# A change to a kernel

A Trainium2 kernel in raw Bass. Each change is traced through the code before it is run; then its result is given, and at the end why.

## The inputs

From the reference program:

~~~python
D_MODEL = 2048
BATCH = 1
SEQ = 256
DEPTH = 1
MLSTM_HEADS = 8
MLSTM_QK_DIM = D_MODEL // 16
MLSTM_V_DIM = D_MODEL // 8
MLSTM_QK_WIDTH = MLSTM_HEADS * MLSTM_QK_DIM
MLSTM_WIDTH = MLSTM_HEADS * MLSTM_V_DIM
CHUNK = 128
CONV_WIDTH = D_MODEL
CONV_K = 3
D_FF = ((8 * D_MODEL // 3 + 255) // 256) * 256
EPS = 1e-6
IN_SIZES = (MLSTM_QK_WIDTH, MLSTM_QK_WIDTH, MLSTM_WIDTH, MLSTM_WIDTH,
            MLSTM_HEADS, MLSTM_HEADS,
            CONV_WIDTH, CONV_WIDTH, CONV_WIDTH,
            D_MODEL, D_MODEL)
IN_WIDTH = sum(IN_SIZES)
kernel_name = "hybrid_mlstm_shortconv_gated_block"
_drawn_inputs = setup_inputs
def setup_inputs(seed: int = 0) -> dict:
    key = jax.random.key(seed)
    ks = jax.random.split(key, 16)
    f32 = jnp.float32
    nrm = lambda k, shape, scale: (jax.random.normal(k, shape, f32) * scale).astype(f32)
    x = jax.random.normal(ks[0], (BATCH, SEQ, D_MODEL), f32)
    norm_mix = 1.0 + nrm(ks[1], (DEPTH, D_MODEL), 0.02)
    w_in = nrm(ks[2], (DEPTH, D_MODEL, IN_WIDTH), D_MODEL ** -0.5)
    b_igate = nrm(ks[3], (DEPTH, MLSTM_HEADS), 0.1)
    b_fgate = (jnp.linspace(3.0, 6.0, MLSTM_HEADS, dtype=f32)[None, :]
               + nrm(ks[4], (DEPTH, MLSTM_HEADS), 0.1))
    conv_w = nrm(ks[5], (DEPTH, CONV_K, CONV_WIDTH), CONV_K ** -0.5)
    mh_norm = 1.0 + nrm(ks[6], (DEPTH, MLSTM_WIDTH), 0.02)
    w_branch_a = nrm(ks[7], (DEPTH, MLSTM_WIDTH, D_MODEL), MLSTM_WIDTH ** -0.5)
    w_branch_b = nrm(ks[8], (DEPTH, CONV_WIDTH, D_MODEL), CONV_WIDTH ** -0.5)
    w_out = nrm(ks[9], (DEPTH, D_MODEL, D_MODEL), D_MODEL ** -0.5)
    norm_ffn = 1.0 + nrm(ks[10], (DEPTH, D_MODEL), 0.02)
    w_gate = nrm(ks[11], (DEPTH, D_MODEL, D_FF), D_MODEL ** -0.5)
    w_up = nrm(ks[12], (DEPTH, D_MODEL, D_FF), D_MODEL ** -0.5)
    w_down = nrm(ks[13], (DEPTH, D_FF, D_MODEL), D_FF ** -0.5)
    norm_final = 1.0 + nrm(ks[14], (D_MODEL,), 0.02)
    return {"x": x, "norm_mix": norm_mix, "w_in": w_in, "b_igate": b_igate, "b_fgate": b_fgate,
            "conv_w": conv_w, "mh_norm": mh_norm, "w_branch_a": w_branch_a,
            "w_branch_b": w_branch_b, "w_out": w_out, "norm_ffn": norm_ffn,
            "w_gate": w_gate, "w_up": w_up, "w_down": w_down, "norm_final": norm_final}
def setup_inputs(seed=0):
    import zlib
    import numpy as np
    out = dict(_drawn_inputs(seed))
    spreads = {}
    factors = {'b_igate': 64.0, 'mh_norm': 8.0, 'norm_ffn': 4.4, 'norm_final': 7.775}
    for name, (base, spread) in spreads.items():
        noise = np.random.default_rng([zlib.crc32(name.encode()), seed]).standard_normal(out[name].shape)
        drawn = base * np.exp(spread * noise) if base else spread * noise
        out[name] = __import__('jax').numpy.asarray(drawn.astype(out[name].dtype))
    for name, factor in factors.items():
        out[name] = (out[name] * factor).astype(out[name].dtype)
    return out
~~~

## The kernel

This version passes the check below. Parts that the changes do not touch are left out, as marked.

~~~python
from contextlib import ExitStack
import numpy as np
import concourse.bass as bass
from concourse import mybir
ALU = mybir.AluOpType
ACT = mybir.ActivationFunctionType
AX = mybir.AxisListType
F32 = mybir.dt.float32
F32R = mybir.dt.float32r
P = 128
COLS = 512
RAW_SLOTS = 4
SPLIT_SLOTS = 2
KB = 4
MASKED = -1e30
EVEN = 112
STEPS = "SsSsSsSs"
PAIR_OF = (0, 2, 1, 3, 4, 6, 5, 7)
LAST_S = 6
PLAIN_OF = (2, 2)
FRONT_S = (((2, 4, 6),) * 3 + ((4, 6),) + ((2, 4, 6),) * 2 + ((4, 6),) * 2 + ((2, 4, 6),) * 4 + ((4, 6),) * 4)
FRONT = 3
FRONT_BANKS = [{n: at + k for at, names in ((p % 2 * 4, ("P2", "Q3", "Q4", "E")),
                                            (4 - p % 2 * 4, ("P1", "P6", "P7", "Q5")))
                for k, n in enumerate(names)} for p in range(len(FRONT_S))]
FORM_STEPS_X = (2, 4, 6)
FIRST_BANKS = ((4, 5), (6, 7))
# ... lines 28 to 34 stand in the diff
    main, other = (0, 4) if odd else (4, 0)
    names = ("P2", "Q5", "Q3", "Q4")
    others = ("P1", "P6", "P7", "FREE")
    return {n: main + k for k, n in enumerate(names)} | {n: other + k for k, n in enumerate(others)}
def starts(turn):
    return isinstance(turn, int) and turn == 0
class Chunk:
    def __init__(self, at, turn=0, stride=0):
        self.at, self.turn, self.stride = at, turn, stride
    def count(self, more):
        return self.at + more + self.turn * self.stride
    def landed(self, other=0):
        return 16 * ((self.at - other) // RAW_SLOTS + 1) + self.turn * (16 * self.stride // RAW_SLOTS)
    def next(self):
        return Chunk(self.at + 1, self.turn, self.stride)
    @property
    def raw(self):
        return self.at % RAW_SLOTS
    @property
    def split(self):
        return self.at % SPLIT_SLOTS
def hybrid_block(nc, x, x_tiles, gains, w_in, w_gates, b_gates, conv_w, w_branch_a, w_branch_b,
                 w_out, w_gate, w_up, w_down, norm_final, out):
    _, SEQ, D = x.shape
    H = b_gates.shape[0]
    DK, DV = D // 16, D // 8
    CHUNK = 128
    RT = SEQ // P
    KC = D // P
    F = w_gate.shape[2]
    FC = F // P
    NB = D // COLS
    FB = F // COLS
# ... lines 68 to 70 left out
    assert RT == 2 and CHUNK == P and DK == P and KC == 16 and NB == 4 and TAPS == 3
# ... lines 72 to 84 left out
    G_DOWN = G_FFN + 2 * FB * BC
# ... lines 86 to 99 left out
    with ExitStack() as ctx:
        BASE = -(-nc.sbuf_base // 64) * 64
        CH = KB * COLS * 4
        AT = KC * SEQ * 4
        RING = BASE
        R1 = RING + (RAW_SLOTS + 2 * SPLIT_SLOTS) * CH
        R2 = R1 + 2 * AT
        R3 = R2 + 2 * AT
        Z = R3 + 2 * AT
        def at(name, shape, dt, offset):
            return nc.alloc_sbuf_tensor_at(name, shape, dt, offset=offset)
# ... lines 111 to 113 left out
        xT_hi, xT_lo = at("xT_hi", [P, KC, SEQ], F32R, R1), at("xT_lo", [P, KC, SEQ], F32R, R1 + AT)
# ... lines 115 to 132 left out
        s = R1
# ... lines 134 to 144 left out
        assert s + 8192 <= R2 + AT and FC * SEQ * 4 == 2 * AT + 12288
# ... lines 146 to 186 left out
        c_cx = [at(f"c_cx{b}", [P, RT, COLS], F32, o) for b, o in enumerate((R2 + 8192, R2 + AT + 12288))]
        nat_of, cb_of = [nat, nat, nat, cb], [cb, cb, cb2, cb3]
        last_tap = at("last_tap", [P, COLS], F32, R3 + 30720)
        taps_of = [taps] * TURNS + [taps[0:2] + [last_tap]] * (NB - TURNS)
        gate_a = [late1, late2, nat, cb2]
        gate_b = [cb, cb3] + [at(f"gate_b{n}", [P, RT, COLS], F32, o) for n, o in ((2, R3 + 12288), (3, R3 + AT + 12288))]
        assert VX + 24576 <= 2 * AT + 12288
        c_pair = [[c_x[:, 0], c_x[:, 1]]] * FRONT + [[t[:] for t in c] for c in (
            (cb2, cb3), (nat, cb), c_cx, (nat, cb2), (cb, cb3), gate_a[0:2], gate_a[2:4], gate_b[0:2], gate_b[2:4])]
        y_t = (at("y_t_hi", [P, 3 * COLS], F32R, R1), at("y_t_lo", [P, 3 * COLS], F32R, R1 + 6144),
               at("y_t_raw", [P, 3, COLS], F32, R1 + 12288))
        y_forms_at = (at("y_form_hi", [P, 2, 4, P], F32R, R1 + 18432), at("y_form_lo", [P, 2, 4, P], F32R, R1 + 22528))
        cu_pick, cu_form_raw = at("cu_pick", [P, 2, 2, SEQ], F32, R1), at("cu_form_raw", [P, 2, 4, P], F32, R1 + 6144)
        hm_pick, hm_form_raw = at("hm_pick", [P, 2, 2, SEQ], F32, Z), at("hm_form_raw", [P, 2, 4, P], F32, Z + 4096)
        c_b = [[at(f"c_b{n}{b}", [P, RT, COLS], F32, o) for b, o in enumerate(offsets)]
               for n, offsets in enumerate(((R3 + AT, R3 + AT + 4096), (Z, Z + VX // 2)))]
        c_a = [at(f"c_a{b}", [P, RT, COLS], F32, R2 + AT + 4096 * b) for b in range(2)]
        y_b = gate_b[0:2] + [at(f"y_b{n}", [P, RT, COLS], F32, R2 + AT + 4096 * n) for n in (2, 3)]
        GATES_AT = FRONT + 3
        GATED = GATES_AT + 6
        c_pair += [[t[:] for t in c] for c in (*c_b, c_a, c_a)]
        t_pair = [(t_hi_x, t_lo_x, t_raw_x)] * FRONT + [late_t] * 9 + [y_t] * 4
        form_pair = [(x_form_hi, x_form_lo)] * FRONT + [late_forms] * 9 + [y_forms_at] * 4
        tile_pair = [(xT_hi, xT_lo)] * GATED + [(cuT_hi, cuT_lo)] * 2 + [(hmT_hi, hmT_lo)] * 2
        mT_hi = at("mT_hi", [P, KC, SEQ], F32R, R2)
        mT_lo = at("mT_lo", [P, 3 * KB, SEQ], F32R, Z)
        mT_lo_end = at("mT_lo_end", [P, KB, SEQ], F32R, R1 + 34 * P * 4)
# ... lines 214 to 228 stand in the diff
        ident = at("ident", [P, P], F32, s)
        causal = at("causal", [P, P], F32, s + 512)
        vecT = at("vecT", [P, 96], F32, s + 1024)
        ones = at("ones", [64, P], F32R, s + 1408)
        cols = at("cols", [P, 6, H], F32, s + 1920)
        head_cols = at("head_cols", [P, 2, 6], F32, s + 2112)
        gate_bias = at("gate_bias", [H, 2], F32, s + 2176)
        half = at("half", [P, 2 * H], F32, s + 2208)
        ss = at("ss", [P, 2 * H], F32, s + 2272)
        rstd = at("rstd", [P, 2 * H], F32, s + 2336)
        ss1 = at("ss1", [P, RT, NB], F32, s + 2400)
        ssx = at("ssx", [P, 2, RT], F32, s + 2432)
        r_x = at("r_x", [P, 2, RT], F32, s + 2464)
        den = at("den", [P, 4], F32, s + 2496)
        sums = at("sums", [P, RT], F32, s + 2528)
        pick = at("pick", [64, H], F32, s + 2560)
        ss_y = at("ss_y", [P, RT, NB + 1], F32, s + 2592)
        assert s + 2632 <= nc.sbuf_usable_end, (s + 2632, nc.sbuf_usable_end)
        A_IN, WK, INT, EMC = 0, 2, 3, 4
        V_MIX, V_MH, V_FN, V_END = 0, KC, 2 * KC, 3 * KC
        ps = ctx.enter_context(nc.psum_tensor("ps", [P, 8, COLS], F32))
        def sem(name):
            return ctx.enter_context(nc.semaphore(name))
        second_landed, second_hi, first_lo = sem("second_landed"), sem("second_hi"), sem("first_lo")
        raw_landed = [sem(f"raw_landed{n}") for n in range(RAW_SLOTS)]
        first_landed, half_hi = [sem(f"first_landed{u}") for u in range(2)], sem("half_hi")
        hi_split, lo_split = sem("hi_split"), sem("lo_split")
        hi_used, lo_used = sem("hi_used"), sem("lo_used")
# ... lines 257 to 260 left out
        x_again, final_landed, stored = sem("x_again"), sem("final_landed"), [sem("stored0"), sem("stored1")]
# ... lines 262 to 290 left out
        down_form_step, down_form_hi_done, down_form_lo_done = (sem("down_form_step"), sem("down_form_hi_done"),
                                                                sem("down_form_lo_done"))
        extra_out = sem("extra_out")
        x_picked, x_form_step, x_form_hi_done, x_form_lo_done = (sem("x_picked"), sem("x_form_step"),
                                                                 sem("x_form_hi_done"), sem("x_form_lo_done"))
        late_form_step, y_form_step = sem("late_form_step"), sem("y_form_step")
        xp1_out, x_extra, x_main = sem("xp1_out"), sem("x_extra"), sem("x_main")
        down_done, y_sum, y_squared, y_total = sem("down_done"), sem("y_sum"), sem("y_squared"), sem("y_total")
        eps_set, y_rstd, y_gained = sem("eps_set"), sem("y_rstd"), sem("y_gained")
        y_left, y_right, stored_left = sem("y_left"), sem("y_right"), sem("stored_left")
        block = ctx.enter_context(nc.Block())
        GRP_HM, GRP_M, GRP_F = 0, NB, 2 * NB
        HI_HM, HI_M = 0, NB * KB
        S_TURNS = STEPS.count("S")
        S_BEFORE = [STEPS[:j].count("S") for j in range(2 * BC)]
        T_STEPS = 3
        FORM_STEPS = (0, 5, 10)
        FIRST_S = STEPS.index("S")
        FORM_AT = (0, 12, 24)
        F_BLOCKS = NB - 1
        FRONT_AT = ((G_QK + 2 * BC, G_V, G_V + 2 * BC) +
                    tuple(G_CONV + 3 * TURNS * BC + 2 * BC * n for n in range(3)) + tuple(G_O + 2 * BC * n for n in range(6)) +
                    tuple(G_Y + 2 * BC * n for n in range(4)))
        PAIRS = len(FRONT_AT)
        T_FRONT = sum(len(s) for s in FRONT_S)
        X_EXTRA = X_MAIN = 4
        def front_turns(p, j):
            return sum(len(s) for s in FRONT_S[:p]) + FRONT_S[p].index(j)
        def front_s_before(p, j):
# ... lines 320 to 338 stand in the diff
        @block.sync
        def _(sp):
            def load(chunk, source, ks=KB):
                if not (isinstance(chunk.turn, int) and chunk.count(0) < RAW_SLOTS):
                    sp.wait_ge(lo_split, chunk.count(1 - RAW_SLOTS))
                dst = w_raw[:, chunk.raw, :]
                if len(source.shape) == 3:
                    dst = dst.rearrange("p (k n) -> p k n", k=ks)
                sp.dma_start(dst, source).then_inc(raw_landed[chunk.raw], 16)
            def load_block(at_chunk, turn, stride, w, col):
                for q in range(BC):
                    load(Chunk(at_chunk + q, turn, stride), w[:, q * KB:(q + 1) * KB, bass.ds(col, COLS)])
            def load_xT(j):
                sp.dma_start(xT_raw[:, 2 * j:2 * j + 2, :], x_tiles[:, 2 * j:2 * j + 2, :]).then_inc(xT_landed[j], 16)
            sp.dma_start(vecT[:, 0:V_END], gains).then_inc(gains_landed, 16)
            load_xT(0)
            sp.dma_start(w_raw[:, 0, CH // 8:CH // 4], w_in_k[:, 1, C_QK:C_QK + 2 * COLS]).then_inc(raw_landed[0], 16)
            for j in range(1, 2 * BC):
                load_xT(j)
                if j == 1:
                    for k in range(2):
                        sp.dma_start(w_raw[:, 1, k * CH // 8:(k + 1) * CH // 8],
                                     w_in_k[:, 2 + k, C_QK:C_QK + 2 * COLS]).then_inc((second_landed, raw_landed[1])[k], 16)
                else:
                    load(Chunk(G_QK + j), w_in_k[:, 2 * j:2 * j + 2, C_QK:C_QK + 2 * COLS], 2)
                if j == RAW_SLOTS - 1:
                    sp.dma_start(wg_raw[:], w_gates).then_inc(wg_landed, 16)
# ... lines 366 to 386 left out
                for n, c in enumerate((C_CB, C_CC, C_CX)):
                    load_block(G_CONV + (3 * i + n) * BC, 0, 0, w_in_k, c + i * COLS)
                load_taps(i)
            for n, c in enumerate((C_CB, C_CC, C_CX)):
                load_x_pair(FRONT + n, c + 2 * COLS)
                if n == 1:
                    load_taps(TURNS)
            for n, c in enumerate((C_O, C_O + 2 * COLS, C_GA, C_GA + 2 * COLS, C_GB, C_GB + 2 * COLS)):
                load_x_pair(GATES_AT + n, c)
            for n, (w, c) in enumerate(((w_b_k, 0), (w_b_k, 2 * COLS), (w_a_k, 0), (w_a_k, 2 * COLS))):
                load_x_pair(GATED + n, c, w)
            load_block(G_OUT, 0, 0, w_out_k, 0)
            load(Chunk(G_OUT + BC), w_out_k[:, 0:KB, COLS:2 * COLS])
            sp.wait_ge(m_done, NB)
            sp.dma_start(x1[:], x_rows).then_inc(x_again, 16)
            for q in range(1, BC):
                load(Chunk(G_OUT + BC + q), w_out_k[:, q * KB:(q + 1) * KB, COLS:2 * COLS])
            with sp.Fori(2, NB) as i:
                load_block(G_OUT, i, BC, w_out_k, i * COLS)
            halves = lambda w: w.rearrange("p (h k) n -> p h k n", h=2)
            raw_units = w_raw[:].rearrange("p s (h u n) -> p s h u n", h=2, u=2)
            def load_pair(i):
                for j in range(2 * BC):
                    c = Chunk(G_FFN + j, i, 2 * BC)
                    sp.wait_ge(lo_split, c.count(1 - RAW_SLOTS))
                    for u, w in ((1, w_gate_k), (0, w_up_k)):
                        sp.dma_start(raw_units[:, c.raw, :, u, :],
# ... lines 414 to 420 stand in the diff
                             w_down_k[:, k:k + 2, col:col + 2 * COLS]).then_inc(raw_landed[chunk.raw], 16)
            with sp.Fori(0, FB) as i:
                load_pair(i)
            for c in range(2 * DN):
                load_down(c)
                if c == DN + 9:
                    sp.wait_ge(lo_used, G_DOWN + DN + 4)
                    sp.dma_start(g_final[:],
                                 norm_final.rearrange("(a n) -> a n", a=1).to_broadcast([P, D])).then_inc(
                                     final_landed, 16)
            for r in range(RT):
                for n in range(NB // 2):
                    c = (NB // 2 + n) * COLS
                    if r == 0:
                        sp.wait_ge(y_left, n + 1)
                        sp.dma_start(out_rows[:, r, n * COLS:(n + 1) * COLS],
                                     y[:, r, n * COLS:(n + 1) * COLS]).then_inc(stored[0], 16)
                    sp.wait_ge(y_right, r * (NB // 2) + n + 1)
                    sp.dma_start(out_rows[:, r, c:c + COLS], y[:, r, c:c + COLS]).then_inc(stored[r], 16)
            sp.wait_ge(stored[0], 16 * NB)
            sp.wait_ge(stored[1], 16 * NB // 2)
            sp.wait_ge(stored_left, 16)
        @block.gpsimd
        def _(pool):
            pool.memset(ident[:], 0.0).then_inc(setup, 1)
            pool.memset(causal[:], 0.0).then_inc(setup, 1)
            pool.wait_ge(setup, 2)
# ... lines 448 to 479 left out
            pool.wait_ge(cols_ready, 1)
            stage(0)
            pool.wait_ge(act_out, A_CONV)
            pool.memset(late1[0:1, 0, :], 0.0).then_inc(late_zero, 1)
            pool.memset(late2[0:2, 0, :], 0.0).then_inc(late_zero, 1)
            with pool.Fori(1, NB) as i:
                stage(i)
            def late_x_forms():
                steps = lambda t: t[:].bitcast(F32).rearrange("p (g k) t -> p g k t", g=4)[:, 1:4, 0:2, :]
                nc.gpsimd.tensor_tensor(out=late_pick[:], in0=steps(xT_hi), in1=steps(xT_lo),
                                        op=ALU.add).then_inc(late_form_step, 1)
                pool.wait_ge(late_form_step, 1)
                for n in range(2):
                    nc.gpsimd.tensor_tensor(out=late_form_raw[:, :, n, :], in0=late_pick[:, :, 0, n * P:(n + 1) * P],
                                            in1=late_pick[:, :, n, P:2 * P] if n else late_pick[:, :, 0, P:2 * P],
                                            op=ALU.subtract).then_inc(late_form_step, 1)
                pool.wait_ge(late_form_step, 3)
                nc.gpsimd.tensor_tensor(out=late_form_raw[:, :, 2, :], in0=late_form_raw[:, :, 1, :],
                                        in1=late_pick[:, :, 0, 0:P], op=ALU.subtract).then_inc(late_form_step, 1)
                pool.wait_ge(late_form_step, 4)
                nc.gpsimd.tensor_tensor(out=late_form_raw[:, :, 3, :], in0=late_form_raw[:, :, 2, :],
                                        in1=late_pick[:, :, 1, 0:P], op=ALU.add).then_inc(late_form_step, 1)
            pool.wait_ge(staged, 2 * NB)
            late_x_forms()
            pool.wait_ge(h_squared, RT * H)
            rstd_of(h_mean, ss[:], ss[:], rstd[:], 1, DV, h_rstd)
# ... lines 506 to 512 stand in the diff
                    pool.wait_ge(act_out_of, 2 * FB - 2)
                if d >= 2:
                    pool.wait_ge(down_form_lo_done, d - 1)
                nc.gpsimd.tensor_tensor(out=raw[:, 0:2, :], in0=actT[:, k, :].rearrange("p (a t) -> p a t", a=2),
                                        in1=actT[:, k:k + 2, P:2 * P], op=ALU.subtract).then_inc(down_form_step, 1)
                pool.wait_ge(down_form_step, 3 * d + 1)
                nc.gpsimd.tensor_tensor(out=raw[:, 2, :], in0=raw[:, 1, :], in1=actT[:, k, 0:P],
                                        op=ALU.subtract).then_inc(down_form_step, 1)
                pool.wait_ge(down_form_step, 3 * d + 2)
                nc.gpsimd.tensor_tensor(out=raw[:, 3, :], in0=raw[:, 2, :], in1=actT[:, k + 1, 0:P],
                                        op=ALU.add).then_inc(down_form_step, 1)
            for d in range(ND):
                down_forms(d)
            for r in range(RT):
                pool.wait_ge(y_total, r + 1)
                nc.gpsimd.tensor_tensor(out=r_x[:, 0, r:r + 1], in0=sums[:, r:r + 1], in1=half[:, 0:1],
                                        op=ALU.pow).then_inc(y_rstd, 1)
        @block.scalar
        def _(act):
            copy = lambda o, i, **kw: nc.scalar.activation(o, i, ACT.Copy, **kw)
            def split(chunk, landed=None):
                if landed is None:
                    act.wait_ge(raw_landed[chunk.raw], chunk.landed(2 * FB * BC if chunk.at >= G_DOWN else 0))
                else:
                    act.wait_ge(*landed)
                if not (isinstance(chunk.turn, int) and chunk.count(0) < SPLIT_SLOTS):
# ... lines 539 to 784 left out
            def pair_split(j, i):
# ... lines 786 to 789 left out
                before = T_FRONT + S_BEFORE[j] + i * S_TURNS
# ... lines 791 to 797 left out
            def first_split(i):
                before = T_FRONT + S_BEFORE[FIRST_S] + i * S_TURNS
# ... lines 800 to 849 left out
                banks = pair_banks(odd)
                for j in range(2 * BC):
                    if j == LAST_S + 1:
                        if not last:
                            first_split(i + 1)
                        act.wait_ge(lo_used, Chunk(G_FFN + LAST_S, i, 2 * BC).count(1))
                        if not first:
                            act.wait_ge(dve_out, V_FFN + i)
                        if first:
                            act.wait_ge(x1_rstd, 1)
                        copy(c_gate[:, 0, :], ps[:, banks["P1"], :]).then_inc(p1_out, 1)
                    if j < 2 * BC - 1:
                        pair_split(j + 1, i)
                    elif last:
                        split(Chunk(G_DOWN))
                        stage(0)
                    else:
                        pair_split(FIRST_S, i + 1)
                    if not first and j == 0:
                        silu(i - 1, 0)
                        silu(i - 1, 1)
                    if not first and j in (5, 6):
                        act_taken(i - 1, j - 5, banks["FREE"])
                    if first and j in (1, 2):
                        f_high(NB - 1, NB, 2, j - 1)
                    if first and j == 2:
                        forms_high(1, form_raw1, FORM_AT[1], FORM_AT[2] - FORM_AT[1])
# ... lines 877 to 890 stand in the diff
                    act.wait_ge(t_step, turns * T_STEPS + T_STEPS)
                    act.wait_ge(lo_used, s_chunk_before(c).count(1))
                    copy(t_hi[:], t_raw[:].rearrange("p u n -> p (u n)")).then_inc(t_hi_done, 1)
                split(chunk)
                stage(c)
            def squares(r, n, at_sum):
                act.wait_ge(y_sum, at_sum)
                nc.scalar.activation(sq_y[:, n % 2], x1[:, r, n * COLS:(n + 1) * COLS], ACT.Square,
                                     scale=float(D) ** -0.5, accum_out=ss_y[:, r, n:n + 1]).then_inc(y_squared, 1)
            def scaled(r, n):
                part = y[:, r, n * COLS:(n + 1) * COLS]
                copy(part, part, scale=r_x[:, 0, r:r + 1]).then_inc(y_left, 1)
            ffn_turn(0, False)
            with act.Fori(0, FB // 2 - 1) as i:
                ffn_turn(i * 2 + 1, True)
                ffn_turn(i * 2 + 2, False)
            ffn_turn(FB - 2, True)
            ffn_turn(FB - 1, False, last=True)
            for c in range(2 * DN):
                g, s = c // DN, c % DN
                if c + 1 < 2 * DN:
                    down_split(c + 1)
                if s == D_LAST + 1:
                    act.wait_ge(lo_used, down_chunk(c).count(0))
                    if g > 0:
                        act.wait_ge(extra_out, g * EXTRA_STEPS)
                    copy(c_gate[:, 0, :], ps[:, DOWN_BANKS[g]["P1"], :]).then_inc(p1_out, 1)
                if c == 0:
                    for r in range(RT):
                        silu(FB - 1, r)
                if c == 2:
                    for h in range(2):
                        act_taken(FB - 1, h, DOWN_BANKS[0][("P7", "Q5")[h]])
                if g == 1 and s in (10, 11):
                    r = s - 10
                    if r == 0:
                        act.wait_ge(lo_used, down_chunk(c).count(0))
# ... lines 928 to 947 left out
        def _(dve):
# ... lines 949 to 1157 left out
            def head_step(step):
# ... lines 1159 to 1173 left out
                STEPS = 7
# ... lines 1175 to 1346 left out
            def pair_split(j, i):
# ... lines 1348 to 1351 left out
                before = T_FRONT + S_BEFORE[j] + i * S_TURNS
# ... lines 1353 to 1359 left out
            def weight_sums(j, i):
                c = Chunk(G_FFN + j, i, 2 * BC)
                before = T_FRONT + S_BEFORE[j] + i * S_TURNS
# ... lines 1363 to 1366 left out
            def down_sums(c):
                chunk = down_chunk(c)
                dve.wait_ge(raw_landed[chunk.raw], chunk.landed(2 * FB * BC))
# ... lines 1370 to 1378 left out
            def forms(g, raw, plain):
                a, b = f_raw[g], f_raw[g + 2]
                sums = KB - plain
                at_s, at_p = slice(0, sums), slice(sums, KB)
                s1, s2, s4 = (raw[:, KB + plain + k * sums:KB + plain + (k + 1) * sums, :] for k in range(3))
                top, low = slice(0, P), slice(P, 2 * P)
                if sums:
                    V.tensor_tensor(s1, a[:, at_s, low], b[:, at_s, low], ALU.subtract).then_inc(form_step, 1)
                V.tensor_tensor(raw[:, 0:KB, :], a[:, :, top], a[:, :, low], ALU.subtract).then_inc(form_step, 1)
                if sums:
                    dve.wait_ge(form_step, FORM_STEPS[g] + 1)
                    V.tensor_tensor(s2, s1, a[:, at_s, top], ALU.subtract).then_inc(form_step, 1)
                V.tensor_tensor(raw[:, KB:KB + plain, :], b[:, at_p, top], b[:, at_p, low],
                                ALU.subtract).then_inc(form_step, 1)
                if sums:
                    dve.wait_ge(form_step, FORM_STEPS[g] + 3)
                    V.tensor_tensor(s4, s2, b[:, at_s, top], ALU.add).then_inc(form_step, 1)
# ... lines 1396 to 1403 left out
            for n in range(NB):
                for q in range(BC):
# ... lines 1406 to 1419 left out
                    if n == NB - 1 and q == 1:
                        forms(0, form_raw0, PLAIN_OF[0])
# ... lines 1422 to 1436 left out
            def ffn_turn(i, odd, last=False):
                first = starts(i)
                banks = pair_banks(odd)
                for j in range(2 * BC):
# ... lines 1441 to 1455 left out
                    if first and j == 2:
                        f_low(NB - 1, NB, 2, 1)
                        forms(1, form_raw1, PLAIN_OF[1])
# ... lines 1459 to 1463 left out
                        pair_split(j + 1, i)
                    elif last:
                        stage(0)
                        split(Chunk(G_DOWN))
                    if first and j == 0:
                        dve.wait_ge(x1_squared, RT * NB)
                        V.tensor_reduce(sums[:], ss1[:], axis=AX.X, op=ALU.add).then_inc(x1_summed, 1)
                    if first and j == 1:
                        f_low(NB - 1, NB, 2, 0)
                    if not first and j == 3:
                        swiglu(i - 1)
                def add(n, out, name, in1, op):
                    if n < 4:
                        dve.wait_ge(bank_done, i * 3 + n)
                    else:
                        dve.wait_ge(lo_used, Chunk(G_FFN + 2 * BC - 1, i, 2 * BC).count(1))
                    V.tensor_tensor(out, ps[:, banks[name], :], in1, op).then_inc(c_step, 1)
                add(1, c_gate[:, 0, :], "P2", c_gate[:, 0, :], ALU.add)
                if not last:
                    pair_split(FIRST_S, i + 1)
                dve.wait_ge(u_step, i * 2 + 2)
                add(2, c_up[:, 0, :], "Q5", c_up[:, 0, :], ALU.subtract)
                add(2, c_up[:, 1, :], "Q5", c_gate[:, 1, :], ALU.subtract)
                dve.wait_ge(c_step, i * 5 + 2)
                add(3, c_up[:, 0, :], "Q3", c_up[:, 0, :], ALU.add)
                add(4, c_gate[:, 1, :], "Q4", c_gate[:, 1, :], ALU.add)
            def stage(c):
# ... lines 1491 to 1504 stand in the diff
                    dve.wait_ge(t_hi_done, down_turns(c) + 1)
                    V.tensor_tensor(t_lo[:], t_raw[:].rearrange("p u n -> p (u n)"), t_hi[:].bitcast(F32),
                                    ALU.subtract).then_inc(t_lo_done, 1)
                split(down_chunk(c))
            block_of = lambda t, r, n: t[:, r, n * COLS:(n + 1) * COLS]
            def take_extra(g, part):
                banks = DOWN_BANKS[g]
                first, second = 2 * g, 2 * g + 1
                done = g * EXTRA_STEPS
                bank = lambda name: ps[:, banks[name], :]
                if part == 0:
                    dve.wait_ge(lo_used, down_chunk(g * DN + D_LAST).count(1))
                    dve.wait_ge(act_turned, 2 * FB)
                    for r in range(RT):
                        V.tensor_tensor(block_of(x1, r, first), bank("Q5"), block_of(x1, r, first),
                                        ALU.add).then_inc(extra_out, 1)
                elif part == 1:
                    dve.wait_ge(p1_out, FB + g + 1)
                    V.tensor_tensor(c_up[:, 0, :], bank("P6"), c_gate[:, 0, :], ALU.add).then_inc(extra_out, 1)
                    dve.wait_ge(extra_out, done + 3)
                    V.tensor_tensor(c_gate[:, 1, :], bank("P7"), c_up[:, 0, :], ALU.add).then_inc(extra_out, 1)
                else:
                    dve.wait_ge(extra_out, done + 4)
                    V.tensor_tensor(block_of(x1, 0, second), block_of(x1, 0, second), c_gate[:, 0, :],
                                    ALU.add).then_inc(extra_out, 1)
                    V.tensor_tensor(block_of(x1, 0, first), block_of(x1, 0, first), c_up[:, 0, :],
# ... lines 1531 to 1541 left out
            with dve.Fori(0, FB // 2 - 1) as i:
                ffn_turn(i * 2 + 1, True)
                ffn_turn(i * 2 + 2, False)
            ffn_turn(FB - 2, True)
            ffn_turn(FB - 1, False, last=True)
            for c in range(2 * DN):
                g, s = c // DN, c % DN
                if is_down_s(c + 2):
                    down_sums(c + 2)
                if c + 1 < 2 * DN:
                    down_split(c + 1)
                if c == 0:
                    swiglu(FB - 1)
                if D_LAST < s <= D_LAST + 3:
                    take_extra(g, s - D_LAST - 1)
                if c == DN:
                    dve.wait_ge(lo_used, down_chunk(c).count(0))
# ... lines 1559 to 1561 left out
                if g == 1 and s in (14, 17):
                    r = (14, 17).index(s)
# ... lines 1564 to 1591 left out
        def _(pe):
# ... lines 1593 to 1636 left out
            E_SUMS = (("P1", "A11", 1), ("P6", "S2", 0), ("P7", "D1", 5), ("P2", "A12", 3), ("Q5", "S1", 4),
                      ("Q3", "S4", 2), ("Q4", "A22", 6))
            E_PLAIN = (("P2", "A11", 1), ("P2", "A12", 3), ("Q3", "A11", 0), ("Q3", "A12", 2),
                       ("Q4", "A21", 1), ("Q4", "A22", 3), ("E", "A21", 0), ("E", "A22", 2))
            EXTRA = ("P1", "P6", "P7", "Q5")
            def front_step(p, j):
# ... lines 1643 to 1645 left out
                def tile(part, name):
# ... lines 1647 to 1649 left out
                    n = ("D1", "S1", "S2", "S4").index(name)
                    return form_pair[p][part][:, FORM_STEPS_X.index(j) - (p >= GATED), n, :]
# ... lines 1652 to 1659 left out
                begun = set()
                for name, t, u in parts:
                    begins = name not in begun and j == (s_steps[0] if name in EXTRA else 0)
                    begun.add(name)
# ... lines 1664 to 1667 left out
                for n, (name, t, u) in enumerate(parts):
                    ends = (j == (s_steps[-1] if name in EXTRA else 2 * BC - 1) and
# ... lines 1670 to 1878 left out
            def tile_of(part, c, name):
                f, form = ((fT_hi, form_hi), (fT_lo, form_lo))[part]
# ... lines 1881 to 1887 left out
                n = FORM_AT[g] + {"D1": k, "D2": KB + p_at, "S1": KB + plain + s_at,
                                  "S2": KB + plain + sums + s_at, "S4": KB + plain + 2 * sums + s_at}[name]
                return form[:, n, :] if n < FORMS else (more_hi, more_lo)[part][:, n - FORMS, :]
            SUMS = (("P1", "A11", 1), ("P6", "S2", 0), ("P7", "D1", 5), ("P2", "A12", 3), ("Q5", "S1", 4),
                    ("Q3", "S4", 2), ("Q4", "A22", 6))
            PLAIN = (("P2", "A11", 1), ("P2", "A12", 3), ("Q5", "A21", 0), ("Q5", "A22", 2),
                     ("Q3", "D1", 0), ("Q3", "D2", 2), ("Q4", "A21", 1), ("Q4", "A22", 3))
            def first_step(c, parts, extra, high, low, i, turns):
# ... lines 1896 to 1898 left out
                for part in own:
                    high(part)
                pe.wait_ge(t_hi_done, turns)
                for part in of_sums:
                    high(part)
# ... lines 1904 to 1909 left out
                for part, added in zip(late, (1, 3, 4)):
# ... lines 1911 to 1914 left out
                    last = high(part)
# ... lines 1916 to 1919 left out
            def pair_step(j, i, odd):
# ... lines 1921 to 1930 left out
                def high(part):
                    name, tile, u = part
                    T.matmul(ps[:, banks[name], :], tile_of(0, k, tile), moving(0, u),
                             start=begins(name) and part is own(name)[0], stop=False)
                    return T.matmul(ps[:, banks[name], :], tile_of(1, k, tile), moving(0, u), start=False, stop=False)
# ... lines 1936 to 1940 left out
                turns = T_FRONT + S_BEFORE[j] + i * S_TURNS + 1
                if j == FIRST_S:
                    first_step(c, parts, extra, high, low, i, turns)
# ... lines 1944 to 1946 left out
                if j == 2 * BC - 1:
                    pe.wait_ge(lo_split, c.count(1))
                    for name in dict.fromkeys(p[0] for p in parts):
                        for part in own(name):
                            last = high(part)
# ... lines 1952 to 1957 left out
                for part in parts:
                    last = high(part)
# ... lines 1960 to 1965 left out
                first = starts(i)
                free = pair_banks(odd)["FREE"]
                for j in range(2 * BC):
                    if first and j == 0:
                        pe.wait_ge(dve_out, V_FFN - 1)
                        pe.wait_ge(f_lo_done, F_BLOCKS)
                        pe.wait_ge(form_lo_done, 1)
                    if first and j == KB:
                        pe.wait_ge(f_lo_done, F_BLOCKS + 2)
                        pe.wait_ge(form_lo_done, 2)
                    if not first and j == 0:
                        pe.wait_ge(u_step, i * 2)
                    pair_step(j, i, odd)
                    if first and j in (0, 1):
                        pe.wait_ge(dve_out, V_FFN)
                        pe.wait_ge(f_raw_done, F_BLOCKS + j)
                        turn_half(x1[:, :, (NB - 1) * COLS:NB * COLS], j, free, f_turned)
                    if not first and j in (4, 5):
                        turn_act(i - 1, j - 4, free)
            ffn_turn(0, False)
            with pe.Fori(0, FB // 2) as i:
                ffn_turn(i * 2 + 1, True)
                ffn_turn(i * 2 + 2, False)
            def down_operands(c):
                chunk = down_chunk(c)
                banks = DOWN_BANKS[c // DN]
                def tile(part, name):
# ... lines 1993 to 2000 stand in the diff
                    return (t_hi, t_lo)[half][:, (u - 4) * COLS:(u - 3) * COLS]
                def high(part, start=False):
                    name, t, u = part
                    T.matmul(ps[:, banks[name], :], tile(0, t), moving(0, u), start=start, stop=False)
                    return T.matmul(ps[:, banks[name], :], tile(1, t), moving(0, u), start=False, stop=False)
                def low(part, stop=False):
                    name, t, u = part
                    return T.matmul(ps[:, banks[name], :], tile(0, t), moving(1, u), start=False, stop=stop)
                return high, low
            def down(c):
                g, s = c // DN, c % DN
                chunk = down_chunk(c)
                high, low = down_operands(c)
                parts = E_SUMS if is_down_s(c) else E_PLAIN
# ... lines 2015 to 2026 stand in the diff
                for n, part in enumerate(parts):
                    name = part[0]
                    ends = s == (D_LAST if name in EXTRA else DN - 1)
                    last = low(part, ends and name not in [p[0] for p in parts[n + 1:]])
                last.then_inc(lo_used, 1)
            for c in range(2 * DN - 2):
# ... lines 2033 to 2043 stand in the diff
                    pe.wait_ge(dve_out, V_FFN + FB)
                    for h in range(2):
                        turn_half(c_up, h, DOWN_BANKS[0][("P7", "Q5")[h]], act_turned)
            for r in range(RT):
                own = E_PLAIN[4 * r:4 * r + 4]
                for c in (2 * DN - 2, 2 * DN - 1):
                    chunk = down_chunk(c)
                    high, low = down_operands(c)
                    if r == 0:
                        pe.wait_ge(hi_split, chunk.count(1))
                        pe.wait_ge(a_lo_staged, c + 1)
                    if c < 2 * DN - 1:
                        for part in own:
                            high(part)
                        if r == 0:
                            pe.wait_ge(lo_split, chunk.count(1))
                        for part in own:
                            low(part)
                        continue
                    for b in range(2):
                        for part in own[2 * b:2 * b + 2]:
                            high(part)
                        if r == 0 and b == 0:
                            pe.wait_ge(lo_split, chunk.count(1))
                        low(own[2 * b])
                        low(own[2 * b + 1], stop=True).then_inc(down_done, 1)
_INS = ["x", "x_tiles", "gains", "w_in", "w_gates", "b_gates", "conv_w", "w_branch_a", "w_branch_b",
# ... lines 2071 to 2095 left out
~~~

## The check

Each version is built for the chip and then run in the instruction-level simulator with its race detector on. The run must end, and the outputs must be finite and agree with the reference within bounds. A version can fail by a data race, a semaphore race, a deadlock, NaN or inf, wrong values, a read of memory that it has not written, or a refusal by the build. The simulator fills memory that was never written with NaN and refuses most reads of bytes that still belong to an earlier tile.

## Change 1, to the kernel above

~~~diff
--- before.py
+++ after.py
@@ -28,7 +28,8 @@
 CONV_BANKS = (4, 6, 0)
 TURNS = 2
 HEAD_STEPS = 6
-DOWN_S = (3, 6, 8, 11, 13, 16, 18)
+DOWN_S = ((3, 6, 9, 12, 15, 18), (3, 5, 7, 9, 11, 13, 15, 18))
+DOWN_FORMS = DOWN_S[0] + (1, 4)
 DOWN_BANKS = [{n: at + k for at, names in ((4 * g, ("P2", "Q3", "Q4", "E")), (4 - 4 * g, ("P1", "P6", "P7", "Q5")))
                for k, n in enumerate(names)} for g in range(2)]
 def pair_banks(odd):
@@ -214,15 +215,15 @@
         sq_x1 = at("sq_x1", [P, COLS], F32, LATE + AT)
         form_raw1 = at("form_raw1", [P, 12, P], F32, LATE)
         a_hi, a_lo = at("a_hi", [P, 2, 2, SEQ], F32R, LATE_F), at("a_lo", [P, 2, 2, SEQ], F32R, LATE_F + AT)
-        ND = len(DOWN_S)
+        ND = len(DOWN_FORMS)
         down_form_hi, down_form_lo = ([at(f"down_form_{n}{d}", [P, 4, P], F32R, LATE_F + h * AT + 4096 + 2048 * d if d < 6
-                                          else R1 + 4096 + 2048 * h) for d in range(ND)]
+                                          else R1 + 4096 * (d - 5) + 2048 * h) for d in range(ND)]
                                       for h, n in enumerate(["hi", "lo"]))
         down_form_raw = at("down_form_raw", [P, 2, 4, P], F32, R1)
-        assert ND <= 7
+        assert len(DOWN_S[1]) == ND == 8
         g_final = at("g_final", [P, D], F32, LATE)
         y = at("y", [P, RT, D], F32, LATE + D * 4)
-        sq_y = at("sq_y", [P, 2, COLS], F32, R1)
+        sq_y = at("sq_y", [P, 2, COLS], F32, R1 + 12288)
         CONST = Z + 2 * AT + 12288
         assert s + 2 * 1056 <= CONST, (s, CONST)
         s = CONST
@@ -320,19 +321,26 @@
             d = FRONT_S[p].index(j)
             return Chunk(FRONT_AT[p] + FRONT_S[p][d - 1] if d else FRONT_AT[p - 1] + FRONT_S[p - 1][-1])
         DN = FC // 2
-        D_LAST = DOWN_S[-1]
+        D_LAST = DOWN_S[0][-1]
+        rest = [[k for k in range(DN) if k not in forms] for forms in (DOWN_S[0], DOWN_FORMS)]
+        DOWN_K = [[DOWN_FORMS[at_s.index(s)] if s in at_s else left.pop(0) for s in range(DN)]
+                  for at_s, left in zip(DOWN_S, rest)]
         EXTRA_STEPS, MAIN_STEPS = 8, 4
         def down_chunk(c):
             return Chunk(G_DOWN + c)
         def is_down_s(c):
-            return c < 2 * DN and c % DN in DOWN_S
+            return c < 2 * DN and c % DN in DOWN_S[c // DN]
+        def down_form(c):
+            return DOWN_S[c // DN].index(c % DN)
+        def forms_new(c):
+            return c < DN or down_form(c) >= len(DOWN_S[0])
         def down_turns(c):
-            return T_FRONT + S_TURNS * FB + c // DN * ND + DOWN_S.index(c % DN)
+            return T_FRONT + S_TURNS * FB + c // DN * len(DOWN_S[0]) + down_form(c)
         def s_chunk_before(c):
-            if c == DOWN_S[0]:
+            if c == DOWN_S[0][0]:
                 return Chunk(G_FFN + LAST_S, FB - 1, 2 * BC)
-            d = DOWN_S.index(c % DN)
-            return down_chunk(c // DN * DN + DOWN_S[d - 1] if d else DN * (c // DN - 1) + D_LAST)
+            d = down_form(c)
+            return down_chunk(c // DN * DN + DOWN_S[c // DN][d - 1] if d else DN * (c // DN - 1) + D_LAST)
         def units(half):
             w = w_hi if half == 0 else w_lo
             return w[:].rearrange("p s (u n) -> p s u n", u=4)
@@ -414,7 +422,7 @@
                                      halves(w)[:, :, PAIR_OF[j], bass.ds(i * COLS, COLS)]).then_inc(
                                          pair_landed[c.raw], 16)
             def load_down(c):
-                k, col = c % DN * 2, c // DN * 2 * COLS
+                k, col = 2 * DOWN_K[c // DN][c % DN], c // DN * 2 * COLS
                 chunk = down_chunk(c)
                 sp.wait_ge(lo_split, chunk.count(1 - RAW_SLOTS))
                 sp.dma_start(w_raw[:, chunk.raw, :].rearrange("p (k n) -> p k n", k=2),
@@ -506,7 +514,7 @@
             pool.wait_ge(x1_summed, 1)
             rstd_of(x1_mean, sums[:], sums[:], r_x[:, 1, :], 1, D, x1_rstd)
             def down_forms(d):
-                k = 2 * DOWN_S[d]
+                k = 2 * DOWN_FORMS[d]
                 raw = down_form_raw[:, d % 2]
                 if d == 0:
                     pool.wait_ge(lo_used, G_DOWN)
@@ -877,14 +885,14 @@
             def stage(c):
                 if c >= 2:
                     act.wait_ge(lo_used, down_chunk(c).count(-1))
-                k = c % DN * 2
+                k = 2 * DOWN_K[c // DN][c % DN]
                 copy(a_hi[:, c % 2], actT[:, k:k + 2, :]).then_inc(a_hi_staged, 1)
             def down_split(c):
                 chunk = down_chunk(c)
                 if is_down_s(c):
                     turns = down_turns(c)
-                    if c < DN:
-                        d = DOWN_S.index(c)
+                    if forms_new(c):
+                        d = down_form(c)
                         act.wait_ge(down_form_step, 3 * (d + 1))
                         copy(down_form_hi[d][:], down_form_raw[:, d % 2]).then_inc(
                             down_form_hi_done, 1)
@@ -1491,14 +1499,14 @@
                 dve.wait_ge(a_hi_staged, c + 1)
                 if c >= 2:
                     dve.wait_ge(lo_used, down_chunk(c).count(-1))
-                k = c % DN * 2
+                k = 2 * DOWN_K[c // DN][c % DN]
                 V.tensor_tensor(a_lo[:, c % 2], actT[:, k:k + 2, :], a_hi[:, c % 2].bitcast(F32),
                                 ALU.subtract).then_inc(a_lo_staged, 1)
             def down_split(c):
                 stage(c)
                 if is_down_s(c):
-                    if c < DN:
-                        d = DOWN_S.index(c)
+                    if forms_new(c):
+                        d = down_form(c)
                         dve.wait_ge(down_form_hi_done, d + 1)
                         V.tensor_tensor(down_form_lo[d][:], down_form_raw[:, d % 2], down_form_hi[d][:].bitcast(F32),
                                         ALU.subtract).then_inc(down_form_lo_done, 1)
@@ -1993,8 +2001,7 @@
                     if name[0] == "A":
                         r = int(name[1]) - 1
                         return (a_hi, a_lo)[part][:, c % 2, int(name[2]) - 1, r * P:(r + 1) * P]
-                    form = (down_form_hi, down_form_lo)[part][DOWN_S.index(c % DN)]
-                    return form[:, ("D1", "S1", "S2", "S4").index(name), :]
+                    return (down_form_hi, down_form_lo)[part][down_form(c)][:, ("D1", "S1", "S2", "S4").index(name), :]
                 def moving(half, u):
                     if u < 4:
                         return units(half)[:, chunk.split, u, :]
@@ -2015,12 +2022,12 @@
                 pe.wait_ge(hi_split, chunk.count(1))
                 pe.wait_ge(a_lo_staged, c + 1)
                 if is_down_s(c):
-                    pe.wait_ge(down_form_lo_done, DOWN_S.index(s) + 1)
+                    pe.wait_ge(down_form_lo_done, down_form(c) + 1)
                     pe.wait_ge(t_hi_done, down_turns(c) + 1)
                 begun = set()
                 for part in parts:
                     name = part[0]
-                    last = high(part, start=name not in begun and s == (DOWN_S[0] if name in EXTRA else 0))
+                    last = high(part, start=name not in begun and s == (DOWN_S[g][0] if name in EXTRA else 0))
                     begun.add(name)
                 last.then_inc(hi_used, 1)
                 pe.wait_ge(lo_split, chunk.count(1))
@@ -2033,11 +2040,11 @@
                 if c == 0:
                     pe.wait_ge(u_step, 2 * FB)
                     pe.wait_ge(act_out_of, 2 * FB - 2)
-                if c == DOWN_S[0]:
+                if c == DOWN_S[0][0]:
                     pe.wait_ge(act_out_of, 2 * FB)
                 if c == DN:
                     pe.wait_ge(extra_out, 4)
-                if c == DN + DOWN_S[0]:
+                if c == DN + DOWN_S[1][0]:
                     pe.wait_ge(y_sum, MAIN_STEPS)
                 down(c)
                 if c == 1:
~~~

### Trace

1. The diff, hunk by hunk.
 - `DOWN_S` becomes two tuples (6 and 8 steps). `DOWN_FORMS = (3,6,9,12,15,18,1,4)` is new.
 - `ND` goes from 7 to 8. Forms 6 and 7 go to `R1 + 4096 * (d - 5) + 2048 * h`, and `sq_y` moves from `R1` to `R1 + 12288`.
 - `DOWN_K`, `down_form` and `forms_new` are added. `down_turns` and `s_chunk_before` are reindexed.
 - `load_down` picks the weight rows through `DOWN_K`.
 - gpsimd `down_forms` uses `DOWN_FORMS`.
 - scalar and vector `stage` and `down_split` use `DOWN_K`, `forms_new` and `down_form`.
 - tensor `tile`, waits and starts are reindexed.

2. Sizes. D_FF: 16384//3 = 5461, rounded up to a multiple of 256, gives 5632. So FC = 44, DN = 22 and FB = 11. AT = 16·256·4 = 16384.

3. Is `DOWN_K` a permutation in each group?
 - Group 0: S steps get `DOWN_FORMS[0..5]` = 3,6,9,12,15,18 at those same s. The other 16 pop in order, so it is the identity.
 - Group 1: S steps 3,5,7,9,11,13,15,18 get 3,6,9,12,15,18,1,4. The 14 left, 0,2,5,7,8,10,11,13,14,16,17,19,20,21, fall on s = 0,1,2,4,6,8,10,12,14,16,17,19,20,21.
 - Each of the 22 pairs appears once. A sum over pairs does not depend on order.

4. Do weights and activations use the same pair? `load_down` reads rows `k:k+2` with `k = 2 * DOWN_K[...]`, and both `stage` functions use the same expression. At c = 37 (s = 15) all give pair 1. `down_form(37)` is 6, and `down_forms(6)` used `k = 2 * DOWN_FORMS[6] = 2`, which is pair 1. At c = 40, form 7 is pair 4 on both sides. At c = 25, form 0 is pair 3. They agree.

5. Are the `actT` rows written before gpsimd reads them? Only d = 0 waits on `act_out_of` reaching 20, so ten blocks of four tiles are in, that is tiles 0..39. The largest form pair is still 18 (tiles 36, 37), and the new ones use tiles 2, 3 and 8, 9. Group 0 staging keeps its old order, so tiles 40..43 are met at c = 20, 21 as before. Group 1 comes later still.

6. Raw form slots. gpsimd at d = 6 writes slot 0 after `down_form_lo_done >= 5`, so form 4, the last user of slot 0, has been read. The vector engine read it after `down_form_hi_done`, so the scalar read is covered too. At d = 7, slot 1 waits for 6, and form 5 is done. Step counts are 3 per form: scalar waits for 21 at form 6 and 24 at form 7, and gpsimd supplies 24 in total.

7. Could those waits form a cycle? `down_form_lo_done` reaches 6 at c = 18 in group 0. gpsimd then finishes d = 7 and only afterwards waits for `y_total`. Scalar needs step 21 when it splits c = 37, long after. Tensor waits for `down_form_lo_done` at 7 for c = 37, which vector gives inside its split of 37. Forms 0..5 in group 1 need at most 6, already met. No cycle appears.

8. Who keeps raw forms 6 and 7 alive? They now sit in `R1 .. R1+4096` until c = 37 and 40, while `squares` runs in group 1 with `y_sum` available. The old `sq_y` at `R1` would have overwritten them. The new one lies at `R1+12288 .. R1+16384`.

9. R1 in bytes. Raw is 0..4096, hi6 4096..6144, lo6 6144..8192, hi7 8192..10240, lo7 10240..12288, and `sq_y` 12288..16384. Nothing overlaps.
 - What lived there earlier? The allocations of `form_hi` and `form_lo` are left out, but the FFN forms likely cover this span.
 - gpsimd waits `lo_used` at `G_DOWN` before the first raw form, and scalar's hi7 follows `down_form_step` 24. All FFN matmuls are finished by then.
 - `sq_y` is written after `y_sum`, in group 1, later than that. The printed lines place no other down-phase buffer in this span; unprinted offsets cannot be checked.

10. Turn numbering. Group 0 gives offsets 0..5, and group 1 gives 6 + (0..7) = 6..13. That is contiguous, 14 in total as before. At c = 25 the offset is 6, following 5 at c = 18. `s_chunk_before(25)` has d = 0 and gives `DN*0 + 18`, the right chunk. `s_chunk_before(27)` is 25. For c = 3 the special case still names the last FFN S chunk.

11. Spacing of two, repeated. Vector computes `down_sums(c+2)` and then `down_split(c+1)`. For S at 25 and 27, sums for 25 run at iteration 23 and its split at 24; sums for 27 come at 25, after `t_raw` was read for `t_lo`.
 - Scalar overwrites `t_hi` for 27 only after `lo_used` passes chunk 25.
 - Tensor can complete 25, since its splits were issued at iteration 24.
 - Raw loads: chunk c+2 needs `lo_split` only through c−2, already issued. The inner lines of `down_sums` are left out, but its turn numbers stay consecutive.

12. The vector waits at s = 14 and 17 come after `down_split` of 15 and 18. For 15 that needs scalar's `t_hi` and form 6, made at scalar's iteration 14. Scalar's square work sits at s = 10, 11, before that, and waits on tensor for chunks already split. No reversed order is seen.

13. PSUM groups. Extra banks start at `DOWN_S[g][0]` = 3 in both groups and stop at `D_LAST` = 18, the last S of both. E_PLAIN banks start at s = 0 and run through s = 21. A group's starting matmul clears its bank's bits, as the Trainium skill states for `first_mm`, and each name keeps its own bank. P2, Q3 and Q4 start at s = 0, before any S step. The special tail c = 42, 43 holds no S step, and its pairs are 20 and 21.

14. Other operands. The new form tiles are `F32R`, written by a scalar copy and a vector subtraction, just as d < 6 are. `DOWN_S` or `ND` in unprinted lines cannot be examined.

15. Weighing. No printed line yields a fault. The riskiest new access is the writing of forms 6 and 7 and `sq_y` in `R1+4096 .. R1+16384`. It is closed by `pool.wait_ge(lo_used, G_DOWN)` ahead of all raw forms, and by the disjoint offsets. The remaining risk is in unprinted buffer offsets and unprinted uses of `DOWN_S`. The forecast is that the check will be passed.

Verdict before the run: it passes the check (chance of passing: 87 in 100).

### Result

The version failed with a data race.

~~~text
RaceCondition: Single-core race (core 0)
WRITE(g_final_178) without proper synchronization with prior op READ(actT_68) which is Pool instruction #66, but this WRITE is only synchronized with Pool instructions through #65. The current op is SDMA packets on HWDGE queue of SP (qSPDynamicHW) engines 0,1,2,3,4,5,6,7,8,9,10,11,12,13,14,15 (#411 on engine 0).
Prior Instruction I-922 :  PL TensorTensor wait:S[down_form_lo_done]>=5 out=[dt.float32@down_form_raw_177_set:[[1024, 128], [1, 256]]] in=[dt.float32@actT_68_set+512:[[11264, 128], [1, 256]], dt.float32@actT_68_set+640:[[11264, 128], [256, 2], [1, 128]]] op=AluOpType.subtract  update:S[down_form_step]++1
Current Instruction I-751 :  SP DMACopy wait:S[lo_used]>=290 out=[dt.float32@g_final_178_set:[[2048, 128], [1, 2048]]] in=[dt.float32@in_norm_final_set:[[0, 128], [1, 2048]]] queue=qSPDynamicHW mode=Copy oob_is_err=True cce_op=AluOpType.bypass single_packet=False ant_dge_precooked=True  update:S[final_landed]+=16
~~~

## Trying a fix

SP's write of `g_final` is ordered only through Pool instruction #65. It conflicts with Pool's #66, the read of `actT` at element 512 under `down_form_lo_done` >= 5. At 256 elements a tile, 512 is tile 2, so this is form 6, pair 1 of `DOWN_FORMS`. The fence `lo_used` >= 290 is `G_DOWN + DN + 4`: four chunks of group 1, formerly pairs 0..3. The tuple `(1, 4)` broke that: group 1 now stages pair 1 at s = 15. Pair 4 comes at s = 18, under `y`, which likely starts at tile 8 and is likely filled from s = 14. A later fence would cover neither the staging of pair 4 nor let `g_final` arrive in time. The two extra pairs are put past both buffers, above pair 11, and at most 19 for Pool's `act_out_of` wait: 16 and 17.

~~~diff
--- before.py
+++ after.py
@@ -30,5 +30,5 @@
 HEAD_STEPS = 6
 DOWN_S = ((3, 6, 9, 12, 15, 18), (3, 5, 7, 9, 11, 13, 15, 18))
-DOWN_FORMS = DOWN_S[0] + (1, 4)
+DOWN_FORMS = DOWN_S[0] + (16, 17)
 DOWN_BANKS = [{n: at + k for at, names in ((4 * g, ("P2", "Q3", "Q4", "E")), (4 - 4 * g, ("P1", "P6", "P7", "Q5")))
                for k, n in enumerate(names)} for g in range(2)]
~~~

Group 1 now takes pairs 0, 1, 2, 3 at s = 0..3, so 290 again covers all of `g_final`. Pairs 4 and 5 come at s = 4 and 6, pairs 8 and 9 at 10 and 7, pair 11 at 14, ahead of the likely `y` writes. Pool reads tiles 32..35, already covered by its wait. Pairs 13, 14 and 17 come later than before, so an unprinted overlay there, or a hidden fault in `R1`, remains the risk. Chance of passing: 82 in 100.

The patched version passed the check.

The run shows every race gone with pairs 16 and 17; no chip run was made. It confirms neither the likely place of `y` nor its filling time, both guesses at left-out lines, as is the remark on a later fence. "at most 19" is no requirement: form 6's wait on `down_form_lo_done` follows tensor's `act_out_of` 22 at c = 3. This cures the fault and keeps all eight forms. That 290 covers all of `g_final` takes `actT` to start at `LATE`, which is set in a left-out line.

## Why change 1 failed

A wait that alone releases a buffer by a count is sound only when every read of the overwritten rows, on whatever engine, is ordered before that wait is met. Before the change, group 1 walked the pairs in order and Pool's only read there, form 0's of pair 3, came before chunk 3 of group 0 could run. That protected the DMA; the rule comes from the message and the code's waits.

A chip can be harmed. The engines are ordered only by semaphores, as the Trainium skill's architecture page states. Besides the Pool read, `stage(37)` comes about twelve chunks after the released overwrite, so norm weights would likely enter the product (not run).

The trace in hindsight. Step 3 is true as arithmetic but stopped short: "A sum over pairs does not depend on order" says nothing of the lifetime of `actT`. Step 4 even placed pair 1 at c = 37. No step visited `sp.wait_ge(lo_used, G_DOWN + DN + 4)`, although it counts chunks of the very order that `DOWN_K` changes.

Four chunks are 4 · 2 · 1024 = 8192 bytes, exactly `g_final`'s `D * 4`; if `actT` starts at `LATE`, that match tells what the wait protects. Step 3's own list puts pairs 0, 2, 5, 3 at s = 0..3. The patched version puts 0, 1, 2, 3 there again.

Step 5 asked only whether the rows are written before Pool reads them, not who overwrites them afterwards. Steps 8 and 9 looked for reuse in R1 alone. Step 15's forecast is therefore false: the wait and the new order of pairs are printed, although the line that lays `actT` under `g_final` is left out.

To carry over. When a change reorders the chunks of a loop, revisit every wait that counts those chunks to release a buffer, and list which rows are still unread, early helper reads on other engines included, when that count is reached.
